# A change to a kernel

A Trainium2 kernel in Tile. Each change is traced through the code before it is run; then its result is given, and at the end why.

## The inputs

From the reference program:

~~~python
D_MODEL = 2048
BATCH = 1
SEQ = 256
DEPTH = 1
N_MEM = 256
D_MIX = D_MODEL
D_CONV = 3 * D_MIX // 8
D_POOL = 3 * D_MIX // 8
D_XATT = D_MIX // 4
CONV_HEAD_DIM = 128
CONV_HEADS = D_CONV // CONV_HEAD_DIM
CONV_WIDTH = 3
POOL_WINDOWS = (2, 4, 8, 16)
POOL_GROUPS = len(POOL_WINDOWS)
POOL_GROUP_DIM = D_POOL // POOL_GROUPS
XATT_HEADS = 4
XATT_HEAD_DIM = D_XATT // XATT_HEADS
D_FF = ((8 * D_MODEL // 3 + 255) // 256) * 256
FFN_CONV_WIDTH = 3
D_IN = 3 * D_CONV + D_POOL + D_XATT
EPS = 1e-6
HEAD_DIM = 128
MIX_WIDTH = D_MODEL
A_HEADS = MIX_WIDTH // (2 * HEAD_DIM)
B_HEADS = MIX_WIDTH // (2 * HEAD_DIM)
A_WIDTH = A_HEADS * HEAD_DIM
B_WIDTH = B_HEADS * HEAD_DIM
DIFF_DIM = HEAD_DIM // 2
IN_WIDTH = 3 * A_WIDTH + 3 * B_WIDTH
DILATED_CONFIGS = ((128, 1), (512, 4), (2048, 16))
ROPE_THETA = 500000.0
ROPE_FRACTION = 4
D_FF_2 = ((-(-8 * D_MODEL // 3) + 255) // 256) * 256
Q_BLOCK = 128
RMS_EPS = 1e-6
SUBLN_EPS = 1e-5
NEG_INF = -1e30
def setup_inputs(seed=0):
    out = dict(first_inputs(seed))
    for name, value in second_inputs(seed + 1).items():
        if name != "x":
            out[name + "_2"] = value
    return out
def setup_inputs(seed=0):
    import zlib
    import numpy as np
    out = dict(_drawn_inputs(seed))
    spreads = {}
    factors = {'g_mem': 8.0,
     'ffn_conv_b': 5.265,
     'norm_attn_2': 2.68,
     'subln_2': 5.867,
     'norm_ffn_2': 4.275,
     'norm_final_2': 2.761}
    for name, (base, spread) in spreads.items():
        noise = np.random.default_rng([zlib.crc32(name.encode()), seed]).standard_normal(out[name].shape)
        drawn = base * np.exp(spread * noise) if base else spread * noise
        out[name] = __import__('jax').numpy.asarray(drawn.astype(out[name].dtype))
    for name, factor in factors.items():
        out[name] = (out[name] * factor).astype(out[name].dtype)
    return out
~~~

## The kernel

This version passes the check below.

~~~python
import math
from contextlib import ExitStack
import numpy as np
import concourse.bass as bass
import concourse.tile as tile
from concourse import mybir
from concourse._compat import with_exitstack
F32 = mybir.dt.float32
F32R = mybir.dt.float32r
I32 = mybir.dt.int32
AF = mybir.ActivationFunctionType
ALU = mybir.AluOpType
AX = mybir.AxisListType
PSUM = bass.MemoryType.PSUM
P = 128
D = 2048
S = 256
KT = D // P
DC = 768
DFF = 5632
FT = DFF // P
PARTS = ((0, 16), (16, 30), (30, 44))
UB = 16
EPS = 1e-6
SUBLN_EPS = 1e-5
WINDOWS = (2, 4, 8, 16)
PAD = 16
POOL_PAIRS = ((0, (0, 1)), (1, (0, 1, 2)), (2, (1, 2)), (3, (3, 4)), (4, (3, 4, 5)), (5, (4, 5)))
LAST_TILES = (12, 18, 13, 19, 14, 20, 15, 21, 16, 22, 23, 17)
GAINS = ("g_mix", "g_mem", "g_ffn", "g_final", "norm_attn_2", "norm_ffn_2", "norm_final_2")
C_CONVW = 16 * len(GAINS)
C_PSCALE = C_CONVW + 18
C_FCW = C_PSCALE + 6
C_FCB = C_FCW + 3 * 2 * FT
C_SUBLN = C_FCB + 2 * FT
NCOL = C_SUBLN + 1
K_IDENT = 0
K_INVK = K_IDENT + P
K_PTBL = K_INVK + 6
K_COSA = K_PTBL + 6 * PAD
K_SINA = K_COSA + S
K_COSB = K_SINA + S
K_SINB = K_COSB + S
K_BIAS = K_SINB + S
NK = K_BIAS + 2 * S
def _rope_table(rot):
    inv = np.float32(500000.0) ** (-np.arange(0, rot, 2, dtype=np.float32) / np.float32(rot))
    ang = inv.astype(np.float32)[:, None] * np.arange(S, dtype=np.float32)[None, :]
    return np.cos(ang), np.sin(ang)
def late_order(ms, ks, late=2):
    ms, ks = list(ms), list(ks)
    if not late:
        return [(m, k) for m in ms for k in ks]
    both = [(m, k) for part in (ks[:-late], ks[-late:]) for m in ms[:2] for k in part]
    return both + [(m, k) for m in ms[2:] for k in ks]
def constants():
    k = np.zeros((P, NK), np.float32)
    k[:, K_IDENT:K_IDENT + P] = np.eye(P, dtype=np.float32)
    for j in range(6):
        for p in range(P):
            w = WINDOWS[(j * P + p) // 192]
            k[p, K_INVK + j] = 1.0 / w
            k[p, K_PTBL + j * PAD:K_PTBL + (j + 1) * PAD] = 1.0 / np.minimum(np.arange(PAD) + 1.0, w)
    c, s = _rope_table(32)
    k[:, K_COSA:K_COSA + S] = 1.0
    k[0:16, K_COSA:K_COSA + S] = c
    k[16:32, K_COSA:K_COSA + S] = c
    k[0:16, K_SINA:K_SINA + S] = -s
    k[16:32, K_SINA:K_SINA + S] = s
    c, s = _rope_table(16)
    k[:, K_COSB:K_COSB + S] = 1.0
    for b in (0, 64):
        k[b:b + 8, K_COSB:K_COSB + S] = c
        k[b + 8:b + 16, K_COSB:K_COSB + S] = c
        k[b:b + 8, K_SINB:K_SINB + S] = -s
        k[b + 8:b + 16, K_SINB:K_SINB + S] = s
    i = np.arange(S)
    d = np.abs(i[:, None] - i[None, :])
    n = (d <= 64).astype(np.float64) + (d % 4 == 0) + (d % 16 == 0)
    bias = np.where(n > 0, np.log(np.maximum(n, 1.0)), -1e30).astype(np.float32)
    k[:, K_BIAS:] = bias.reshape(2, P, S).transpose(1, 0, 2).reshape(P, 2 * S)
    return k
@with_exitstack
def tile_two_blocks(ctx: ExitStack, tc: tile.TileContext, a: dict, out: bass.AP):
    nc = tc.nc
    pool = lambda name, bufs, **kw: ctx.enter_context(tc.tile_pool(name=name, bufs=bufs, **kw))
    cst = pool("cst", 1)
    wraw_p = pool("wraw", 3)
    whi_p = pool("whi", 4)
    wlo_p = pool("wlo", 4)
    big = pool("big", 1)
    t1 = pool("t1", 14)
    qk_p = pool("qk", 6)
    t2 = pool("t2", 4)
    pl_p = pool("pl", 1)
    sm = pool("sm", 4)
    acc_p = pool("acc", 4, space=PSUM)
    s_p = pool("s_ps", 2, space=PSUM)
    m_p = pool("m_ps", 2, space=PSUM)
    kc = cst.tile([P, NK], F32, name="kc")
    vec = cst.tile([P, NCOL], F32, name="vec")
    ones = cst.tile([P, P], F32, name="ones")
    ident = kc[:, K_IDENT:K_IDENT + P]
    X = big.tile([P, KT, S], F32, name="X")
    A = big.tile([P, KT, 2 * S], F32R, name="A")
    def gain(name, kt):
        c = GAINS.index(name) * KT + kt
        return vec[:, c:c + 1]
    def col(c):
        return vec[:, c:c + 1]
    units = []
    posts = {}
    extras = {}
    running = []
    def post(t, fn):
        posts.setdefault(t, []).append(fn)
    def extra(t, fn):
        extras.setdefault(t, []).append(fn)
    def stage(t):
        for g in running[:]:
            if next(g, running) is running:
                running.remove(g)
        for fn in posts.pop(t, ()):
            g = fn()
            if g is not None and next(g, running) is not running:
                running.append(g)
    raws = {}
    halves = {}
    HB = UB * P // 2
    def prefetch(i):
        if i < len(units) and i not in raws:
            src, width, _ = units[i]
            raw = wraw_p.tile([P, UB * P], F32, tag="raw", name=f"raw{i}")
            pieces = 4 if i == 0 else 1
            n = width // pieces
            for q in range(pieces):
                nc.sync.dma_start(raw[:, q * n:(q + 1) * n], src[:, q * n:(q + 1) * n])
            raws[i] = raw
    def split_hi(j):
        i, second = divmod(j, 2)
        c0 = HB * second
        if i >= len(units) or c0 >= units[i][1]:
            return
        n = min(units[i][1] - c0, HB)
        hi = whi_p.tile([P, HB], F32R, tag="hi", name=f"hi{j}")
        nc.scalar.activation(hi[:, :n], raws[i][:, c0:c0 + n], AF.Copy)
        halves[j] = (hi, None)
    def split_lo(j):
        i, second = divmod(j, 2)
        c0 = HB * second
        if i >= len(units) or c0 >= units[i][1]:
            return
        n = min(units[i][1] - c0, HB)
        hi = halves[j][0]
        lo = wlo_p.tile([P, HB], F32R, tag="lo", name=f"lo{j}")
        nc.vector.tensor_tensor(out=lo[:, :n], in0=raws[i][:, c0:c0 + n], in1=hi[:, :n].bitcast(F32), op=ALU.subtract)
        halves[j] = (hi, lo)
    def weights(i, c0, c1):
        j = 2 * i + c0 // HB
        hi, lo = halves[j]
        c = slice(c0 % HB, (c1 - 1) % HB + 1)
        return hi[:, c], lo[:, c]
    def add_unit(src, width, emit):
        units.append((src, width, emit))
        return len(units) - 1
    def ws_units(src, blocks, done, ready=0):
        accs = {}
        for u in range(0, len(blocks), UB):
            part = blocks[u:u + UB]
            def emit(i, q, part=part):
                for b, (m, mov, st, sp) in list(enumerate(part))[4 * q:4 * q + 4]:
                    if st:
                        accs[m] = acc_p.tile([P, 2 * S], F32, tag="acc", name="acc")
                    hi, lo = weights(i, b * P, (b + 1) * P)
                    a, x = accs[m], mov()
                    if not sp:
                        nc.tensor.matmul(a, lhsT=hi, rhs=x, start=st, stop=False)
                    nc.tensor.matmul(a[:, S:], lhsT=lo, rhs=x[:, :S], start=False, stop=False)
                    if sp:
                        nc.tensor.matmul(a, lhsT=hi, rhs=x, start=st, stop=True)
            i = add_unit(src[u // UB], len(part) * P, emit)
            for b, (m, _, _, sp) in enumerate(part):
                if sp:
                    post(max(4 * i + b // 4 + 1, ready), lambda m=m: done(m, accs.pop(m)))
    act_movs = [lambda kt=kt: A[:, kt, :] for kt in range(KT)]
    def full_blocks(ms, movs, late=2):
        n = len(movs)
        return [(m, movs[k], k == 0, k == n - 1) for m, k in late_order(ms, range(n), late)]
    def vs_units(src, act, done, ready=0):
        accs = []
        for g in range(KT // 4):
            def emit(i, b, g=g):
                if g == 0 and b == 0:
                    for _ in range(2):
                        ac = acc_p.tile([P, 512], F32, tag="acc", name="acc")
                        accs.append(ac)
                kt = 4 * g + b
                x = act()[:, kt, :]
                hi, lo = weights(i, b * 512, (b + 1) * 512)
                for t in range(2):
                    xh, xl = x[:, t * P:(t + 1) * P], x[:, S + t * P:S + (t + 1) * P]
                    nc.tensor.matmul(accs[t], lhsT=xh, rhs=hi, start=kt == 0, stop=False)
                    nc.tensor.matmul(accs[t], lhsT=xh, rhs=lo, start=False, stop=False)
                    nc.tensor.matmul(accs[t], lhsT=xl, rhs=hi, start=False, stop=kt == KT - 1)
            i = add_unit(src[g], UB * P, emit)
        for t in range(2):
            post(max(4 * i + 4, ready) + t, lambda t=t: done(t, accs[t]))
    def rsqrt_small(src, n, scale, eps):
        v = sm.tile([P, n], F32, tag=f"rs_v{n}", name="rs_v")
        y = sm.tile([P, n], F32, tag=f"rs_y{n}", name="rs_y")
        t = sm.tile([P, n], F32, tag=f"rs_t{n}", name="rs_t")
        nc.vector.tensor_scalar(out=v, in0=src, scalar1=scale, scalar2=eps, op0=ALU.mult, op1=ALU.add)
        nc.vector.tensor_scalar(out=y.bitcast(I32), in0=v.bitcast(I32), scalar1=-0.5, scalar2=float(0x5F3759DF),
                                op0=ALU.mult, op1=ALU.add)
        for _ in range(3):
            nc.vector.tensor_tensor(out=t, in0=y, in1=y, op=ALU.mult)
            nc.vector.scalar_tensor_tensor(out=t, in0=t, scalar=-0.5, in1=v, op0=ALU.mult, op1=ALU.mult)
            nc.vector.scalar_tensor_tensor(out=y, in0=t, scalar=1.5, in1=y, op0=ALU.add, op1=ALU.mult)
        return y
    class Norm:
        def __init__(self, name, n=KT):
            self.sq = big.tile([P, S], F32, tag="sq", name=f"sq_{name}", bufs=1)
            self.R = big.tile([P, S], F32, tag="R", name=f"R_{name}", bufs=2)
            self.n, self.of = 0, n
        def add(self, x):
            self.n += 1
            if self.n == 1:
                nc.scalar.activation(self.sq, x, AF.Square)
                return
            q = t1.tile([P, S], F32, tag="t", name="sqt")
            nc.scalar.activation(q, x, AF.Square)
            if self.n < self.of:
                nc.gpsimd.tensor_tensor(out=self.sq, in0=self.sq, in1=q, op=ALU.add)
            else:
                self.last = q
        def columns(self, dst):
            for t in range(2):
                x = slice(t * P, (t + 1) * P)
                nc.tensor.matmul(dst[:, t:t + 1], lhsT=self.sq[:, x], rhs=ones[:, 0:1], start=True, stop=False)
                nc.tensor.matmul(dst[:, t:t + 1], lhsT=self.last[:, x], rhs=ones[:, 0:1], start=False, stop=True)
        def sums(self):
            self.ps = m_p.tile([P, 512], F32, tag="m", name="nps")
            self.columns(self.ps)
        def solve(self):
            self.r = rsqrt_small(self.ps[:, 0:2], 2, 1.0 / D, EPS)
            self.dg = t1.tile([P, 2, P], F32, tag="t", name="dg")
            for t in range(2):
                nc.vector.tensor_scalar(out=self.dg[:, t, :], in0=ident, scalar1=self.r[:, t:t + 1], scalar2=None,
                                        op0=ALU.mult)
        def spread(self):
            self.ps2 = m_p.tile([P, 512], F32, tag="m", name="nps2")
            nc.tensor.matmul(self.ps2[:, :S], lhsT=ones, rhs=self.dg.rearrange("p a b -> p (a b)"),
                             start=True, stop=True)
        def keep(self):
            nc.scalar.activation(self.R, self.ps2[:, :S], AF.Copy)
        def at(self, t):
            extra(t + 2, self.sums)
            post(t + 3, self.solve)
            extra(t + 7, self.spread)
            post(t + 8, self.keep)
            return t + 8
    class TwoNorms(Norm):
        def __init__(self, name):
            super().__init__(name)
            self.inner = Norm.__new__(Norm)
            self.inner.sq = big.tile([P, S], F32, tag="sq2", name=f"sq2_{name}", bufs=1)
            self.inner.n, self.inner.of = 0, KT
            self.R1 = self.inner.sq
        def sums(self):
            self.ps = m_p.tile([P, 512], F32, tag="m", name="nps")
            self.columns(self.ps)
            self.inner.columns(self.ps[:, 2:])
        def solve(self):
            r1 = rsqrt_small(self.ps[:, 2:4], 2, 1.0 / D, EPS)
            ms = sm.tile([P, 2], F32, tag="ms", name="ms")
            nc.vector.tensor_tensor(out=ms, in0=self.ps[:, 0:2], in1=r1, op=ALU.mult)
            nc.vector.tensor_tensor(out=ms, in0=ms, in1=r1, op=ALU.mult)
            r2 = rsqrt_small(ms, 2, 1.0 / D, EPS)
            self.r = sm.tile([P, 2], F32, tag="r12", name="r12", bufs=1)
            nc.vector.tensor_tensor(out=self.r, in0=r1, in1=r2, op=ALU.mult)
            self.dg = t2.tile([P, 2, 2, P], F32, tag="t2", name="dg2")
            for n, r in enumerate((self.r, r1)):
                for t in range(2):
                    nc.vector.tensor_scalar(out=self.dg[:, n, t, :], in0=ident, scalar1=r[:, t:t + 1], scalar2=None,
                                            op0=ALU.mult)
        def spread(self):
            self.ps2 = m_p.tile([P, 512], F32, tag="m", name="nps2")
            nc.tensor.matmul(self.ps2, lhsT=ones, rhs=self.dg.rearrange("p n a b -> p (n a b)"), start=True, stop=True)
        def keep(self):
            nc.scalar.activation(self.R, self.ps2[:, :S], AF.Copy)
            nc.scalar.activation(self.R1, self.ps2[:, S:], AF.Copy)
    def put_act(kt, g, x, a):
        hi = a[:, kt, :S]
        nc.vector.tensor_scalar(out=hi, in0=x, scalar1=g, scalar2=None, op0=ALU.mult)
        nc.vector.scalar_tensor_tensor(out=a[:, kt, S:], in0=x, scalar=g, in1=hi.bitcast(F32),
                                       op0=ALU.mult, op1=ALU.subtract)
    def put_pair(hl, src, scale=None):
        h = hl[:, :S]
        if scale is None:
            nc.scalar.activation(h, src, AF.Copy)
            yield
            nc.vector.tensor_tensor(out=hl[:, S:], in0=src, in1=h.bitcast(F32), op=ALU.subtract)
        else:
            nc.scalar.activation(h, src, AF.Copy, scale=scale)
            yield
            nc.vector.scalar_tensor_tensor(out=hl[:, S:], in0=src, scalar=scale, in1=h.bitcast(F32),
                                           op0=ALU.mult, op1=ALU.subtract)
    def whole(acc, dst=None):
        z = t1.tile([P, S], F32, tag="t", name="z")
        nc.scalar.activation(z, acc[:, S:], AF.Copy)
        yield
        nc.vector.tensor_tensor(out=z if dst is None else dst, in0=acc[:, :S], in1=z, op=ALU.add)
        return z if dst is None else dst
    def scaled(acc, R, dst=None):
        z = yield from whole(acc)
        d = z if dst is None else dst
        nc.vector.tensor_tensor(out=d, in0=z, in1=R, op=ALU.mult)
        return d
    def scores(q, k, parts=(slice(0, P),)):
        ps = [s_p.tile([P, 2, S], F32, tag="s", name="s_ps") for _ in parts]
        for t in range(2):
            for c, pp in enumerate(parts):
                nc.tensor.matmul(ps[c][:, t, :], lhsT=q[pp, t * P:(t + 1) * P], rhs=k[pp, :], start=True, stop=True)
        return ps
    def softmax(src, scale, normalise=True):
        mx = sm.tile([P, 2], F32, tag="mx", name="mx")
        nc.vector.tensor_reduce(out=mx, in_=src, op=ALU.max, axis=AX.X, negate=True)
        if scale != 1.0:
            nc.vector.tensor_scalar(out=mx, in0=mx, scalar1=scale, scalar2=None, op0=ALU.mult)
        yield
        p = t2.tile([P, 2, S], F32, tag="t2", name="probs")
        su = sm.tile([P, 2], F32, tag="su", name="su")
        for t in range(2):
            nc.scalar.activation(p[:, t, :], src[:, t, :], AF.Exp, bias=mx[:, t:t + 1], scale=scale,
                                 accum_out=su[:, t:t + 1])
        yield
        rs = sm.tile([P, 2], F32, tag="rsu", name="rsu")
        nc.vector.reciprocal(out=rs, in_=su)
        if normalise:
            for t in range(2):
                nc.scalar.activation(p[:, t, :], p[:, t, :], AF.Copy, scale=rs[:, t:t + 1])
        return p, rs
    def head_times(t0, s0, s1, s2, s3, s4, s5):
        extra(t0, s0)
        post(t0 + 2, s1)
        extra(t0 + 6, s2)
        post(t0 + 8, s3)
        extra(t0 + 9, s4)
        post(t0 + 11, s5)
    def transposed(p):
        ps = m_p.tile([P, 2, S], F32, tag="m", name="pT_ps")
        for j in range(2):
            for t in range(2):
                nc.tensor.transpose(ps[:, j, t * P:(t + 1) * P], p[:, t, j * P:(j + 1) * P], ident)
        return ps
    def kept_t(ps):
        pt = t2.tile([P, 2, S], F32, tag="t2", name="pT")
        nc.scalar.activation(pt, ps, AF.Copy)
        return pt
    stg = big.tile([P, KT + KT * S], F32, tag="stg", name="mem")
    gm = stg[:, :KT]
    mem_t = stg[:, KT:].rearrange("p (k t) -> p k t", k=KT)
    M = big.tile([P, KT, 2 * S], F32R, tag="mix", name="M")
    lam_in = t2.tile([P, 4, 64], F32, tag="t2", name="lam_in")
    def load_mem(k0, k1):
        c = slice(KT + k0 * S if k0 else 0, KT + k1 * S)
        nc.sync.dma_start(stg[:, c], a["mem"][:, c])
    def first_units():
        n = 4 * P
        for i in range(3):
            raws[i] = wraw_p.tile([P, UB * P], F32, tag="raw", name=f"raw{i}")
            for q in range(4):
                load_mem(4 * i + q, 4 * i + q + 1)
                nc.sync.dma_start(raws[i][:, q * n:(q + 1) * n], units[i][0][:, q * n:(q + 1) * n])
        load_mem(12, 16)
        warm = m_p.tile([P, 512], F32, tag="m", name="warm")
        for _ in range(9):
            nc.tensor.matmul(warm[:, :P], lhsT=ones, rhs=ones, start=True, stop=True)
        for j in range(4):
            hi = whi_p.tile([P, HB], F32R, tag="hi", name=f"hi{j}")
            lo = wlo_p.tile([P, HB], F32R, tag="lo", name=f"lo{j}")
            for q in range(2):
                c = slice(q * n, (q + 1) * n)
                r = raws[j // 2][:, (j % 2) * HB + q * n:(j % 2) * HB + (q + 1) * n]
                nc.scalar.activation(hi[:, c], r, AF.Copy)
                mem_act(2 * j + q)
                nc.vector.tensor_tensor(out=lo[:, c], in0=r, in1=hi[:, c].bitcast(F32), op=ALU.subtract)
            halves[j] = (hi, lo)
    def constant_loads():
        nc.sync.dma_start(kc[:, :K_COSA], a["kc"][:, :K_COSA])
        nc.sync.dma_start(vec, a["vec"])
    def x_load(q):
        nc.sync.dma_start(X[:, 4 * q:4 * q + 4, :], a["x"][:, 4 * q:4 * q + 4, :])
    def later_loads():
        nc.sync.dma_start(lam_in.rearrange("p a b -> p (a b)"), a["lam"].partition_broadcast(P))
        nc.sync.dma_start(kc[:, K_COSA:], a["kc"][:, K_COSA:])
    lam = cst.tile([P, 1], F32, name="lam")
    slg = cst.tile([P, 1], F32, name="slg")
    def lambdas():
        pr = t2.tile([P, 2, 64], F32, tag="t2", name="lam_pr")
        li = lam_in.rearrange("p (a b) d -> p a b d", b=2)
        nc.vector.tensor_tensor(out=pr, in0=li[:, :, 0, :], in1=li[:, :, 1, :], op=ALU.mult)
        sl = sm.tile([P, 2], F32, tag="lam_s", name="lam_s", bufs=1)
        nc.vector.tensor_reduce(out=sl, in_=pr, op=ALU.add, axis=AX.X)
        nc.scalar.activation(sl, sl, AF.Exp)
        lam0 = 0.8 - 0.6 * math.exp(-0.3 * 0)
        nc.vector.scalar_tensor_tensor(out=lam, in0=sl[:, 0:1], scalar=lam0, in1=sl[:, 1:2],
                                       op0=ALU.add, op1=ALU.subtract)
        nc.vector.tensor_scalar(out=slg, in0=col(C_SUBLN), scalar1=1.0 - lam0, scalar2=None, op0=ALU.mult)
    n_mem = Norm("mem")
    n_x = Norm("x")
    kqv = {}
    def mem_act(kt):
        put_act(kt, gm[:, kt:kt + 1], mem_t[:, kt, :], M)
    def mem_sq(kt):
        n_mem.add(mem_t[:, kt, :])
    def x_act(kt):
        put_act(kt, gain("g_mix", kt), X[:, kt, :], A)
        n_x.add(X[:, kt, :])
    def new_kqv():
        kqv["t"] = big.tile([P, 12 * S], F32, tag="stg", name="kqv")
    def k_sb(h):
        return kqv["t"][:, h * S:(h + 1) * S]
    def v_sb(t):
        return kqv["t"][:, (4 + 2 * t) * S:(6 + 2 * t) * S]
    def q_sb(h):
        return kqv["t"][:, (8 + h) * S:(9 + h) * S]
    post(1, constant_loads)
    for kt in range(8, KT):
        post((6 if kt < 12 else 10) + kt % 4 // 2, lambda kt=kt: mem_act(kt))
    for kt in range(KT):
        post(4 + kt // 2, lambda kt=kt: mem_sq(kt))
    r_mem = n_mem.at(11)
    post(r_mem, new_kqv)
    mem_mov = [lambda kt=kt: M[:, kt, :] for kt in range(KT)]
    def mem_v_done(t, acc):
        nc.scalar.activation(v_sb(t), acc, AF.Copy, scale=n_mem.r[:, t:t + 1])
    vs_units(a["w_v"], lambda: M, mem_v_done, ready=r_mem)
    ws_units(a["w_k"], full_blocks(range(4), mem_mov), lambda h, acc: scaled(acc, n_mem.R, k_sb(h)), ready=r_mem)
    for q in range(4):
        post(4 * q + 3, lambda q=q: x_load(q))
    post(20, later_loads)
    for kt in range(KT):
        post(14 + kt, lambda kt=kt: x_act(kt))
    post(40, lambdas)
    r_x = n_x.at(29)
    mix = {}
    def new_mix():
        mix["t"] = big.tile([P, KT, 2 * S], F32R, tag="mix", name="mix")
    u_q = len(units)
    assert u_q == 8
    post(4 * u_q, new_mix)
    ws_units(a["w_in"], full_blocks(range(4), act_movs), lambda h, acc: scaled(acc, n_x.R, q_sb(h)), ready=r_x)
    att_scale = 1.0 / math.sqrt(P)
    def xatt_head(h, t0):
        st = {}
        def s0():
            st["s"] = scores(q_sb(h), k_sb(h))[0]
        def s1():
            st["p"], _ = yield from softmax(st["s"], att_scale)
        def s2():
            st["tp"] = transposed(st["p"])
        def s3():
            st["pt"] = kept_t(st["tp"])
        def s4():
            o = m_p.tile([P, 512], F32, tag="m", name="o_ps")
            for j in range(2):
                nc.tensor.matmul(o[:, :S], lhsT=v_sb(j)[:, h * P:(h + 1) * P], rhs=st["pt"][:, j, :],
                                 start=j == 0, stop=j == 1)
            st["o"] = o
        def s5():
            yield from put_pair(mix["t"][:, 12 + h, :], st["o"][:, :S])
        head_times(t0, s0, s1, s2, s3, s4, s5)
    for h in range(4):
        xatt_head(h, 4 * u_q + 12 + 9 * h)
    pooled_hl = {}
    pads = [pl_p.tile([P, PAD + S], F32, name=f"pad{j}") for j in range(3)]
    def clear_pads():
        for t in pads:
            nc.gpsimd.memset(t[:, :PAD], 0.0)
    post(4, clear_pads)
    def pooled(j, acc):
        v, s, o = pads
        lo_w = WINDOWS[(j * P) // 192]
        hi_w = WINDOWS[(j * P + P - 1) // 192]
        yield from scaled(acc, n_x.R, v[:, PAD:])
        yield
        cur, nxt = v, s
        w = 1
        while w < hi_w:
            nc.vector.tensor_tensor(out=nxt[:, PAD:], in0=cur[:, PAD:], in1=cur[:, PAD - w:PAD + S - w], op=ALU.add)
            if lo_w <= w:
                nc.vector.tensor_copy(nxt[0:64, PAD:], cur[0:64, PAD:])
            prev = cur
            cur = nxt
            nxt = o if prev is v else prev
            w *= 2
            if w == 4:
                yield
        sm_t = cur
        yield
        pf = t1.tile([P, S], F32, tag="t", name="pf")
        nc.vector.scalar_tensor_tensor(out=pf, in0=sm_t[:, PAD:], scalar=kc[:, K_INVK + j:K_INVK + j + 1],
                                       in1=v[:, PAD:], op0=ALU.mult, op1=ALU.subtract)
        nc.vector.tensor_tensor(out=pf[:, :PAD], in0=sm_t[:, PAD:2 * PAD],
                                in1=kc[:, K_PTBL + j * PAD:K_PTBL + (j + 1) * PAD], op=ALU.mult)
        nc.vector.tensor_tensor(out=pf[:, :PAD], in0=pf[:, :PAD], in1=v[:, PAD:2 * PAD], op=ALU.subtract)
        pooled_hl[j] = qk_p.tile([P, 2 * S], F32R, tag="qk", name=f"poolHL{j}")
        yield from put_pair(pooled_hl[j], pf)
    ws_units(a["w_in"][4:], full_blocks(range(6), act_movs, 0), pooled, ready=r_x)
    conv = {}
    def conv_z(m, acc):
        i, what = divmod(m, 3)
        z = yield from scaled(acc, n_x.R)
        conv[what] = z
        if what == 1:
            u = conv[0]
            nc.vector.tensor_tensor(out=u, in0=conv[0], in1=z, op=ALU.mult)
            conv["c"] = yield from causal(u, [col(C_CONVW + 3 * i + j) for j in range(3)], None)
        elif what == 2:
            o = t1.tile([P, S], F32, tag="t", name="co")
            nc.vector.tensor_tensor(out=o, in0=conv["c"], in1=z, op=ALU.mult)
            yield from put_pair(mix["t"][:, i, :], o)
    def causal(z, w, b):
        c = t1.tile([P, S], F32, tag="t", name="c")
        if b is None:
            nc.scalar.activation(c, z, AF.Copy, scale=w[2])
        else:
            nc.scalar.activation(c, z, AF.Identity, scale=w[2], bias=b)
        yield
        for s in (1, 2):
            nc.vector.scalar_tensor_tensor(out=c[:, s:], in0=z[:, :S - s], scalar=w[2 - s], in1=c[:, s:],
                                           op0=ALU.mult, op1=ALU.add)
        return c
    ws_units(a["w_in"][10:], full_blocks(range(12), act_movs), conv_z, ready=r_x)
    def pool_out(j, acc):
        z = yield from whole(acc)
        yield from put_pair(mix["t"][:, 6 + j, :], z, scale=col(C_PSCALE + j))
    def conv_or_pool(m, acc):
        return pool_out(m - 18, acc) if m >= 18 else conv_z(m, acc)
    last_blocks = []
    for m in LAST_TILES:
        if m < 18:
            last_blocks += full_blocks([m], act_movs, 0)
        else:
            j, ins = POOL_PAIRS[m - 18]
            last_blocks += [(m, (lambda i=i: pooled_hl[i]), i == ins[0], i == ins[-1]) for i in ins]
    ws_units(a["w_mix"], last_blocks, conv_or_pool, ready=r_x)
    def residual(gname, norm, scaled_to=None):
        def add(dst, m, acc):
            nc.vector.tensor_tensor(out=dst, in0=acc[:, :S], in1=X[:, m, :], op=ALU.add)
            nc.vector.tensor_tensor(out=dst, in0=acc[:, S:], in1=dst, op=ALU.add)
        def twice(m, acc):
            x = t1.tile([P, S], F32, tag="t", name="xr")
            add(x, m, acc)
            nc.vector.tensor_scalar(out=X[:, m, :], in0=x, scalar1=gain("g_final", m), scalar2=None, op0=ALU.mult)
            put_act(m, gain(gname, m), X[:, m, :], A)
            norm.inner.add(x)
            norm.add(X[:, m, :])
        def done(m, acc):
            x = X[:, m, :]
            add(x, m, acc)
            if gname is not None:
                put_act(m, gain(gname, m), x, A)
            if norm is not None:
                norm.add(x)
            if scaled_to is not None:
                nc.vector.tensor_scalar(out=scaled_to()[:, m, :], in0=x, scalar1=gain("norm_final_2", m), scalar2=None,
                                        op0=ALU.mult)
        return twice if isinstance(norm, TwoNorms) else done
    mix_mov = [lambda kt=kt: mix["t"][:, kt, :] for kt in [12, 13, 14, 15] + list(range(6, 12)) + list(range(6))]
    n_f = Norm("ffn")
    ws_units(a["w_out"], full_blocks(range(KT), mix_mov), residual("g_ffn", n_f))
    r_f = n_f.at(4 * len(units))
    hid = {}
    def feed_forward(up, down, gate_val, ready, following):
        u0 = d0 = 0
        for part, (f0, f1) in enumerate(PARTS):
            nt = f1 - f0
            def new_hid():
                hid["t"] = big.tile([P, KT, 2 * S], F32R, tag="mix", name="hid")
            post(max(4 * len(units) + 2, ready), new_hid)
            ws_units(up[u0:], full_blocks(range(2 * f0, 2 * f1), act_movs),
                     lambda m, acc, f0=f0: gate_val(m, acc, f0), ready=ready)
            u0 += 2 * nt
            movs = [lambda k=k: hid["t"][:, k, :] for k in range(nt)]
            last = part == len(PARTS) - 1
            ws_units(down[d0:], full_blocks(range(KT), movs), following if last else residual(None, None))
            d0 += nt
    gv = {}
    def conv_gate(m, acc, f0):
        f, is_val = divmod(m, 2)
        ch = f + FT * is_val
        z = yield from scaled(acc, n_f.R)
        c = yield from causal(z, [col(C_FCW + 3 * ch + j) for j in range(3)], col(C_FCB + ch))
        yield from glu(c, is_val, f - f0)
    def glu(c, is_val, k):
        if not is_val:
            s = t1.tile([P, S], F32, tag="t", name="silu")
            nc.scalar.activation(s, c, AF.Silu)
            gv[k] = s
        else:
            yield
            o = t1.tile([P, S], F32, tag="t", name="hid")
            nc.vector.tensor_tensor(out=o, in0=gv.pop(k), in1=c, op=ALU.mult)
            yield from put_pair(hid["t"][:, k, :], o)
    n_a = TwoNorms("attn")
    feed_forward(a["w_up"], a["w_down"], conv_gate, r_f, residual("norm_attn_2", n_a))
    r_a = n_a.at(4 * len(units))
    vv = {}
    def new_vv():
        vv["t"] = big.tile([P, 2, D], F32, tag="stg", name="vv")
        mix["t"] = big.tile([P, KT, 2 * S], F32R, tag="mix", name="y")
        for c in (K_COSA, K_COSB, K_SINA, K_SINB):
            nc.vector.tensor_tensor(out=kc[:, c:c + S], in0=kc[:, c:c + S], in1=n_a.R, op=ALU.mult)
    def scale_x(kt):
        nc.vector.tensor_tensor(out=X[:, kt, :], in0=X[:, kt, :], in1=n_a.R1, op=ALU.mult)
    post(r_a, new_vv)
    for kt in range(KT):
        post(r_a + 2 + kt, lambda kt=kt: scale_x(kt))
    def keep_v(base):
        def done(t, acc):
            nc.scalar.activation(vv["t"][:, t, base:base + 512], acc, AF.Copy, scale=n_a.r[:, t:t + 1])
        return done
    qk = {}
    def rope(kind):
        np_ = 32 if kind == "a" else P
        cc, ss = (K_COSA, K_SINA) if kind == "a" else (K_COSB, K_SINB)
        half = 16 if kind == "a" else 8
        mask = list(range(32))
        for i in range(half):
            mask[i], mask[i + half] = i + half, i
        def done(m, acc):
            u = yield from whole(acc)
            h, is_k = divmod(m, 2)
            if not is_k:
                qk[kind, h] = qk_p.tile([P, 2, S], F32, tag="qk", name="qk")
            z = qk[kind, h][:, is_k, :]
            w = t1.tile([P, S], F32, tag="t", name="rw")
            nc.vector.stream_shuffle(w[:np_, :], u[:np_, :], mask=mask)
            nc.vector.tensor_tensor(out=z, in0=u, in1=kc[:, cc:cc + S], op=ALU.mult)
            yield
            nc.vector.tensor_tensor(out=w[:np_, :], in0=w[:np_, :], in1=kc[:np_, ss:ss + S], op=ALU.mult)
            nc.vector.tensor_tensor(out=z[:np_, :], in0=z[:np_, :], in1=w[:np_, :], op=ALU.add)
        return done
    def head_a(h, t0):
        st = {}
        def s0():
            st["s"] = scores(qk["a", h][:, 0, :], qk["a", h][:, 1, :])[0]
        def s1():
            b = t2.tile([P, 2, S], F32, tag="t2", name="sb")
            nc.vector.scalar_tensor_tensor(out=b.rearrange("p a b -> p (a b)"), in0=st["s"].rearrange("p a b -> p (a b)"),
                                           scalar=P ** -0.5, in1=kc[:, K_BIAS:], op0=ALU.mult, op1=ALU.add)
            st["p"], _ = yield from softmax(b, 1.0)
        def s2():
            st["tp"] = transposed(st["p"])
        def s3():
            st["pt"] = kept_t(st["tp"])
        def s4():
            o = m_p.tile([P, 512], F32, tag="m", name="o_ps")
            for j in range(2):
                nc.tensor.matmul(o[:, :S], lhsT=vv["t"][:, j, h * P:(h + 1) * P], rhs=st["pt"][:, j, :],
                                 start=j == 0, stop=j == 1)
            st["o"] = o
        def s5():
            yield from put_pair(mix["t"][:, h, :], st["o"][:, :S])
        head_times(t0, s0, s1, s2, s3, s4, s5)
    def head_b(h, t0):
        st = {}
        def s0():
            st["s"] = scores(qk["b", h][:, 0, :], qk["b", h][:, 1, :], (slice(0, 64), slice(64, P)))
        def s1():
            first, second = softmax(st["s"][0], 0.125, False), softmax(st["s"][1], 0.125, False)
            for _ in range(2):
                next(first)
                next(second)
                yield
            (p0, r0), (p1, r1) = [value_of(g) for g in (first, second)]
            rl = sm.tile([P, 2], F32, tag="rl", name="rl")
            nc.vector.tensor_scalar(out=rl, in0=r1, scalar1=lam[:, 0:1], scalar2=None, op0=ALU.mult)
            for t in range(2):
                nc.scalar.activation(p1[:, t, :], p1[:, t, :], AF.Copy, scale=rl[:, t:t + 1])
            yield
            for t in range(2):
                nc.vector.scalar_tensor_tensor(out=p0[:, t, :], in0=p0[:, t, :], scalar=r0[:, t:t + 1],
                                               in1=p1[:, t, :], op0=ALU.mult, op1=ALU.subtract)
            st["p"] = p0
        def s2():
            st["tp"] = transposed(st["p"])
        def s3():
            st["pt"] = kept_t(st["tp"])
        def s4():
            o = m_p.tile([P, 2, P], F32, tag="m", name="o_ps")
            for t in range(2):
                for j in range(2):
                    nc.tensor.matmul(o[:, t, :], lhsT=st["pt"][:, j, t * P:(t + 1) * P],
                                     rhs=vv["t"][:, j, (8 + h) * P:(9 + h) * P], start=j == 0, stop=j == 1)
            st["o"] = o
        def s5():
            y = t1.tile([P, 2, P], F32, tag="t", name="y")
            sq = t1.tile([P, 2, P], F32, tag="t", name="ysq")
            su = sm.tile([P, 2], F32, tag="ysu", name="ysu")
            for t in range(2):
                nc.scalar.activation(sq[:, t, :], st["o"][:, t, :], AF.Square, accum_out=su[:, t:t + 1])
            yield
            r = rsqrt_small(su, 2, 1.0 / P, SUBLN_EPS)
            for t in range(2):
                nc.scalar.activation(y[:, t, :], st["o"][:, t, :], AF.Copy, scale=r[:, t:t + 1])
            st["y"] = y
        def s6():
            yt = m_p.tile([P, 512], F32, tag="m", name="yT_ps")
            for t in range(2):
                nc.tensor.transpose(yt[:, t * P:(t + 1) * P], st["y"][:, t, :], ident)
            st["yt"] = yt
        def s7():
            yield from put_pair(mix["t"][:, 8 + h, :], st["yt"][:, :S], scale=slg)
        head_times(t0, s0, s1, s2, s3, s4, s5)
        extra(t0 + 14, s6)
        post(t0 + 16, s7)
    def value_of(g):
        try:
            next(g)
        except StopIteration as e:
            return e.value
    for c in range(2):
        vs_units(a["w_vb"][4 * c:], lambda: A, keep_v(1024 + 512 * c), ready=r_a)
    t0 = 4 * len(units) + 11
    for h in range(8):
        head_b(h, t0 + 11 * h)
    ws_units(a["w_qkb"], full_blocks(range(16), act_movs), rope("b"))
    for c in range(2):
        vs_units(a["w_va"][4 * c:], lambda: A, keep_v(512 * c))
    t0 = 4 * len(units) + 11
    for h in range(8):
        head_a(h, t0 + 8 * h)
    ws_units(a["w_qka"], full_blocks(range(16), act_movs), rope("a"))
    n_g = Norm("ffn2")
    y_mov = [lambda kt=kt: mix["t"][:, kt, :] for kt in range(KT)]
    ws_units(a["w_out_2"], full_blocks(range(KT), y_mov[8:]), residual(None, None))
    ws_units(a["w_out_2"][8:], full_blocks(range(KT), y_mov[:8]), residual("norm_ffn_2", n_g))
    r_g = n_g.at(4 * len(units))
    def gate_up(m, acc, f0):
        f, is_val = divmod(m, 2)
        z = yield from scaled(acc, n_g.R)
        yield from glu(z, is_val, f - f0)
    n_e = Norm("end")
    end = {}
    def new_end():
        end["t"] = big.tile([P, KT, S], F32, tag="stg", name="end")
    post(4 * len(units), new_end)
    feed_forward(a["w_gu_2"], a["w_down_2"], gate_up, r_g, residual(None, n_e, lambda: end["t"]))
    def finish():
        n_e.sums()
        n_e.solve()
        n_e.spread()
        n_e.keep()
        o = end["t"]
        for engine, k0, k1, R in ((nc.vector, 0, 1, n_e.ps2[:, :S]), (nc.gpsimd, 12, 14, n_e.R), (nc.vector, 1, 3, n_e.R),
                                  (nc.vector, 3, 6, n_e.R), (nc.gpsimd, 14, 16, n_e.R), (nc.vector, 6, 9, n_e.R),
                                  (nc.vector, 9, 12, n_e.R)):
            x = o[:, k0:k1, :]
            engine.tensor_tensor(out=x, in0=x, in1=R.unsqueeze(1).to_broadcast([P, k1 - k0, S]), op=ALU.mult)
            nc.sync.dma_start(out[:, k0:k1, :], x)
    def emit_all():
        nc.vector.memset(ones, 1.0)
        first_units()
        n = len(units)
        for t in range(4 * n):
            i, q = divmod(t, 4)
            if q == 0:
                prefetch(i + 3)
            if q == 2:
                split_hi(2 * i + 4)
            stage(t)
            if q == 0 and i:
                split_lo(2 * i + 2)
                split_hi(2 * i + 3)
            elif q == 1 and i:
                split_lo(2 * i + 3)
            units[i][2](i, q)
            for fn in extras.pop(t, ()):
                fn()
        t = 4 * n
        while posts or extras or running:
            stage(t)
            for fn in extras.pop(t, ()):
                fn()
            t += 1
        finish()
    with tc.manual_schedule():
        emit_all()
def _blocks(w, order):
    k, n = w.shape
    b = w.reshape(k // P, P, n // P, P)
    return b[np.array([r for r, _ in order]), :, np.array([c for _, c in order]), :]
def _units(blocks):
    n = -len(blocks) % UB
    if n:
        blocks = np.concatenate([blocks, np.zeros((n, P, P), blocks.dtype)])
    return np.ascontiguousarray(blocks.reshape(-1, UB, P, P).transpose(0, 2, 1, 3)).reshape(-1, P, UB * P)
def _rows(w):
    return np.ascontiguousarray(w.reshape(KT, P, -1).transpose(1, 0, 2))
def _moving(w):
    n = w.shape[1] // 512
    return np.ascontiguousarray(w.reshape(4, 4, P, n, 512).transpose(3, 0, 2, 1, 4)).reshape(-1, P, 4 * 512)
def _cols(w, cols, rows=None, late=2):
    rows = range(w.shape[0] // P) if rows is None else rows
    return _units(_blocks(w, [(r, c) for c, r in late_order(cols, rows, late)]))
def _layout(i):
    f = {k: np.asarray(v) for k, v in i.items()}
    a = {}
    vec = [f[n].reshape(KT, P).T for n in GAINS]
    vec.append(f["conv_w"][0].reshape(3, 6, P).transpose(2, 1, 0).reshape(P, 18))
    vec.append(f["pool_scale"][0].reshape(6, P).T)
    vec.append(f["ffn_conv_w"][0].reshape(3, 2 * FT, P).transpose(2, 1, 0).reshape(P, 6 * FT))
    vec.append(f["ffn_conv_b"][0].reshape(2 * FT, P).T)
    vec.append(f["subln_2"].reshape(1, P).T)
    a["vec"] = np.ascontiguousarray(np.concatenate(vec, axis=1))
    a["kc"] = constants()
    a["lam"] = np.ascontiguousarray(f["lambda_qk_2"].reshape(256))
    a["x"] = _rows(f["x"][0].T)
    a["mem"] = np.concatenate([f["g_mem"].reshape(KT, P).T, _rows(f["mem"][0].T).reshape(P, -1)], axis=1)
    w_kv = f["w_kv"][0]
    a["w_k"] = _cols(w_kv, range(4))
    a["w_v"] = _moving(w_kv[:, 512:])
    conv = [c + 6 * t for c in range(6) for t in (1, 2, 0)]
    a["w_in"] = np.concatenate([_cols(f["w_in"][0], c, late=late) for c, late in (
        (range(24, 28), 2), (range(18, 24), 0), (conv[:12], 2))])
    pw = np.zeros((DC, DC), np.float32)
    for g in range(4):
        pw[192 * g:192 * g + 192, 192 * g:192 * g + 192] = f["pool_w"][0, g]
    a["w_mix"] = _units(np.concatenate([
        _blocks(f["w_in"][0], [(k, conv[m]) for k in range(KT)]) if m < 18 else
        _blocks(pw, [(i, m - 18) for i in POOL_PAIRS[m - 18][1]]) for m in LAST_TILES]))
    a["w_out"] = _cols(f["w_out"][0], range(KT), [12, 13, 14, 15] + list(range(6, 12)) + list(range(6)))
    def up(w):
        return np.concatenate([_cols(w, [c for t in range(f0, f1) for c in (t, FT + t)]) for f0, f1 in PARTS])
    def down(w):
        return np.concatenate([_cols(w, range(KT), range(f0, f1)) for f0, f1 in PARTS])
    a["w_up"] = up(f["w_up"][0])
    a["w_down"] = down(f["w_down"][0])
    w2 = f["w_in_2"][0]
    a["w_va"] = _moving(w2[:, 2048:3072])
    a["w_qka"] = _cols(w2, [c for h in range(8) for c in (h, 8 + h)])
    a["w_vb"] = _moving(w2[:, 5120:])
    a["w_qkb"] = _cols(w2, [c for h in range(8) for c in (24 + h, 32 + h)])
    a["w_out_2"] = np.concatenate([_cols(f["w_out_2"][0], range(KT), r) for r in (range(8, 16), range(8))])
    a["w_gu_2"] = up(np.concatenate([f["w_gate_2"][0], f["w_up_2"][0]], axis=1))
    a["w_down_2"] = down(f["w_down_2"][0])
    return a
def kernel(**inputs):
    import concourse.bacc as _bacc
    from concourse.bass_utils import run_bass_kernel_spmd as _run
    arrays = _layout(inputs)
    nc = _bacc.Bacc("TRN2", target_bir_lowering=False, num_devices=1)
    aps = {k: nc.dram_tensor(f"in_{k}", v.shape, mybir.dt.from_np(v.dtype), kind="ExternalInput").ap()
           for k, v in arrays.items()}
    out = nc.dram_tensor("out_0", (P, KT, S), F32, kind="ExternalOutput").ap()
    with tile.TileContext(nc) as tc:
        tile_two_blocks(tc, aps, out)
    r = _run(nc, [{f"in_{k}": v for k, v in arrays.items()}], core_ids=[0])
    return np.ascontiguousarray(r.results[0]["out_0"].transpose(2, 1, 0).reshape(1, S, D))
~~~

## The check

Each version is built for the chip and then run in the instruction-level simulator with its race detector on. The run must end, and the outputs must be finite and agree with the reference within bounds. A version can fail by a data race, a semaphore race, a deadlock, NaN or inf, wrong values, a read of memory that it has not written, or a refusal by the build. The simulator fills memory that was never written with NaN and refuses most reads of bytes that still belong to an earlier tile. Tile gives a tile its slot at its first write; tiles of one tag take their slots in the order in which the code first writes them, while other ready work may be reordered; a deadlock over slots is found when the kernel is built.

## Change 1, to the kernel above

~~~diff
--- before.py
+++ after.py
@@ -163,6 +163,12 @@
     def add_unit(src, width, emit):
         units.append((src, width, emit))
         return len(units) - 1
+    def product(acc, hi, lo, x, first, last):
+        if not last:
+            nc.tensor.matmul(acc, lhsT=hi, rhs=x, start=first, stop=False)
+        nc.tensor.matmul(acc[:, S:], lhsT=lo, rhs=x[:, :S], start=False, stop=False)
+        if last:
+            nc.tensor.matmul(acc, lhsT=hi, rhs=x, start=False, stop=True)
     def ws_units(src, blocks, done, ready=0):
         accs = {}
         for u in range(0, len(blocks), UB):
@@ -172,12 +178,7 @@
                     if st:
                         accs[m] = acc_p.tile([P, 2 * S], F32, tag="acc", name="acc")
                     hi, lo = weights(i, b * P, (b + 1) * P)
-                    a, x = accs[m], mov()
-                    if not sp:
-                        nc.tensor.matmul(a, lhsT=hi, rhs=x, start=st, stop=False)
-                    nc.tensor.matmul(a[:, S:], lhsT=lo, rhs=x[:, :S], start=False, stop=False)
-                    if sp:
-                        nc.tensor.matmul(a, lhsT=hi, rhs=x, start=st, stop=True)
+                    product(accs[m], hi, lo, mov(), st, sp)
             i = add_unit(src[u // UB], len(part) * P, emit)
             for b, (m, _, _, sp) in enumerate(part):
                 if sp:
@@ -186,23 +187,25 @@
     def full_blocks(ms, movs, late=2):
         n = len(movs)
         return [(m, movs[k], k == 0, k == n - 1) for m, k in late_order(ms, range(n), late)]
+    def vs_unit(src, act, g, accs):
+        def emit(i, b):
+            if g == 0 and b == 0:
+                for _ in range(2):
+                    ac = acc_p.tile([P, 512], F32, tag="acc", name="acc")
+                    accs.append(ac)
+            kt = 4 * g + b
+            x = act()[:, kt, :]
+            hi, lo = weights(i, b * 512, (b + 1) * 512)
+            for t in range(2):
+                xh, xl = x[:, t * P:(t + 1) * P], x[:, S + t * P:S + (t + 1) * P]
+                nc.tensor.matmul(accs[t], lhsT=xh, rhs=hi, start=kt == 0, stop=False)
+                nc.tensor.matmul(accs[t], lhsT=xh, rhs=lo, start=False, stop=False)
+                nc.tensor.matmul(accs[t], lhsT=xl, rhs=hi, start=False, stop=kt == KT - 1)
+        return add_unit(src, UB * P, emit)
     def vs_units(src, act, done, ready=0):
         accs = []
         for g in range(KT // 4):
-            def emit(i, b, g=g):
-                if g == 0 and b == 0:
-                    for _ in range(2):
-                        ac = acc_p.tile([P, 512], F32, tag="acc", name="acc")
-                        accs.append(ac)
-                kt = 4 * g + b
-                x = act()[:, kt, :]
-                hi, lo = weights(i, b * 512, (b + 1) * 512)
-                for t in range(2):
-                    xh, xl = x[:, t * P:(t + 1) * P], x[:, S + t * P:S + (t + 1) * P]
-                    nc.tensor.matmul(accs[t], lhsT=xh, rhs=hi, start=kt == 0, stop=False)
-                    nc.tensor.matmul(accs[t], lhsT=xh, rhs=lo, start=False, stop=False)
-                    nc.tensor.matmul(accs[t], lhsT=xl, rhs=hi, start=False, stop=kt == KT - 1)
-            i = add_unit(src[g], UB * P, emit)
+            i = vs_unit(src[g], act, g, accs)
         for t in range(2):
             post(max(4 * i + 4, ready) + t, lambda t=t: done(t, accs[t]))
     def rsqrt_small(src, n, scale, eps):
@@ -218,10 +221,10 @@
             nc.vector.scalar_tensor_tensor(out=y, in0=t, scalar=1.5, in1=y, op0=ALU.add, op1=ALU.mult)
         return y
     class Norm:
-        def __init__(self, name, n=KT):
-            self.sq = big.tile([P, S], F32, tag="sq", name=f"sq_{name}", bufs=1)
+        def __init__(self, name, tag="sq"):
+            self.sq = big.tile([P, S], F32, tag=tag, name=f"sq_{name}", bufs=1)
             self.R = big.tile([P, S], F32, tag="R", name=f"R_{name}", bufs=2)
-            self.n, self.of = 0, n
+            self.n, self.of = 0, KT
         def add(self, x):
             self.n += 1
             if self.n == 1:
@@ -370,9 +373,9 @@
         for i in range(3):
             raws[i] = wraw_p.tile([P, UB * P], F32, tag="raw", name=f"raw{i}")
             for q in range(4):
-                load_mem(4 * i + q, 4 * i + q + 1)
+                if i != 1:
+                    load_mem(2 * i + q, 2 * i + q + 1)
                 nc.sync.dma_start(raws[i][:, q * n:(q + 1) * n], units[i][0][:, q * n:(q + 1) * n])
-        load_mem(12, 16)
         warm = m_p.tile([P, 512], F32, tag="m", name="warm")
         for _ in range(9):
             nc.tensor.matmul(warm[:, :P], lhsT=ones, rhs=ones, start=True, stop=True)
@@ -383,7 +386,8 @@
                 c = slice(q * n, (q + 1) * n)
                 r = raws[j // 2][:, (j % 2) * HB + q * n:(j % 2) * HB + (q + 1) * n]
                 nc.scalar.activation(hi[:, c], r, AF.Copy)
-                mem_act(2 * j + q)
+                if j < 2:
+                    mem_act(2 * j + q)
                 nc.vector.tensor_tensor(out=lo[:, c], in0=r, in1=hi[:, c].bitcast(F32), op=ALU.subtract)
             halves[j] = (hi, lo)
     def constant_loads():
@@ -408,7 +412,7 @@
                                        op0=ALU.add, op1=ALU.subtract)
         nc.vector.tensor_scalar(out=slg, in0=col(C_SUBLN), scalar1=1.0 - lam0, scalar2=None, op0=ALU.mult)
     n_mem = Norm("mem")
-    n_x = Norm("x")
+    n_x = Norm("x", "sq2")
     kqv = {}
     def mem_act(kt):
         put_act(kt, gm[:, kt:kt + 1], mem_t[:, kt, :], M)
@@ -426,24 +430,43 @@
     def q_sb(h):
         return kqv["t"][:, (8 + h) * S:(9 + h) * S]
     post(1, constant_loads)
-    for kt in range(8, KT):
-        post((6 if kt < 12 else 10) + kt % 4 // 2, lambda kt=kt: mem_act(kt))
+    post(5, lambda: load_mem(8, 12))
+    post(13, lambda: load_mem(12, 16))
+    for kt in range(4, KT):
+        post(2 + 7 * (kt // 4 - 1) + kt % 4 // 2, lambda kt=kt: mem_act(kt))
     for kt in range(KT):
-        post(4 + kt // 2, lambda kt=kt: mem_sq(kt))
-    r_mem = n_mem.at(11)
+        post(4 + kt, lambda kt=kt: mem_sq(kt))
+    r_mem = n_mem.at(19)
     post(r_mem, new_kqv)
-    mem_mov = [lambda kt=kt: M[:, kt, :] for kt in range(KT)]
     def mem_v_done(t, acc):
         nc.scalar.activation(v_sb(t), acc, AF.Copy, scale=n_mem.r[:, t:t + 1])
-    vs_units(a["w_v"], lambda: M, mem_v_done, ready=r_mem)
-    ws_units(a["w_k"], full_blocks(range(4), mem_mov), lambda h, acc: scaled(acc, n_mem.R, k_sb(h)), ready=r_mem)
+    k_accs, v_accs = [], []
+    for g in range(4):
+        vs_unit(a["w_v"][g], lambda: M, g, v_accs)
+        def emit(i, b, g=g):
+            kt = 4 * g + b
+            if kt == 0:
+                for _ in range(2):
+                    ac = acc_p.tile([P, 2 * S], F32, tag="acc", name="acc")
+                    k_accs.append(ac)
+                for _ in range(2):
+                    ac = s_p.tile([P, 2 * S], F32, tag="s", name="acc_s")
+                    k_accs.append(ac)
+            for m in range(4):
+                hi, lo = weights(i, (4 * b + m) * P, (4 * b + m + 1) * P)
+                product(k_accs[m], hi, lo, M[:, kt, :], kt == 0, kt == KT - 1)
+        i = add_unit(a["w_k"][g], UB * P, emit)
+    for t in range(2):
+        post(4 * i + t, lambda t=t: mem_v_done(t, v_accs[t]))
+    for h in range(4):
+        post(4 * i + 4 + h // 2, lambda h=h: scaled(k_accs[h], n_mem.R, k_sb(h)))
     for q in range(4):
-        post(4 * q + 3, lambda q=q: x_load(q))
-    post(20, later_loads)
+        post(4 * q + 9, lambda q=q: x_load(q))
+    post(25, later_loads)
     for kt in range(KT):
-        post(14 + kt, lambda kt=kt: x_act(kt))
+        post(17 + kt, lambda kt=kt: x_act(kt))
     post(40, lambdas)
-    r_x = n_x.at(29)
+    r_x = n_x.at(32)
     mix = {}
     def new_mix():
         mix["t"] = big.tile([P, KT, 2 * S], F32R, tag="mix", name="mix")
@@ -821,7 +844,7 @@
     a["x"] = _rows(f["x"][0].T)
     a["mem"] = np.concatenate([f["g_mem"].reshape(KT, P).T, _rows(f["mem"][0].T).reshape(P, -1)], axis=1)
     w_kv = f["w_kv"][0]
-    a["w_k"] = _cols(w_kv, range(4))
+    a["w_k"] = _units(_blocks(w_kv, [(k, m) for k in range(KT) for m in range(4)]))
     a["w_v"] = _moving(w_kv[:, 512:])
     conv = [c + 6 * t for c in range(6) for t in (1, 2, 0)]
     a["w_in"] = np.concatenate([_cols(f["w_in"][0], c, late=late) for c, late in (
~~~

### Trace

1. The hunks in order.
   - `product` is factored out of the `ws_units` emit: the same three matmuls, on one accumulator bank.
   - `vs_unit` is factored out of `vs_units`.
   - `Norm.__init__` takes a tag; its count is always KT.
   - `first_units` loads mem rows 0..7 only, beside raw0 and raw2, and runs `mem_act` for 0..3.
   - `n_x` moves to tag "sq2".
   - The mem/K/V section now alternates V and K units, holds two K accumulators in tag "s", and has new post times.
   - The `w_k` host layout becomes k-major.

2. `product`. Does the last matmul lose a flag? Before, it had `start=st`; now it has `start=False`. They differ only for a block that is both first and last. The `full_blocks` lists have at least 8 entries, and each entry of `POOL_PAIRS` has two or three. In the K emit first is `kt == 0` and last is `kt == 15`. So the first matmul on each bank is always the full 512-column one with `start=True`, ahead of the lo matmul on `a[:, S:]`. The flags that reach the engine are unchanged.

3. Unit numbering. The loop over g adds V0,K0,V1,K1,V2,K2,V3,K3 as units 0..7, so `assert u_q == 8` holds and `i` ends at 7. For weight order, `_blocks` lists (k, m) with m fastest and `_units` packs 16 blocks, so unit g has block 4b+m = (row 4g+b, column m). The emit reads `(4 * b + m) * P`. Trip g=0, b=0, m=0 reads columns 0..127 of half 0. Trip g=2, b=2, m=1 reads block 9, columns 128..255 of half 1, and uses M row 10. Trip g=3, b=3, m=3 reads block 15 and uses row 15. Host and kernel agree.

4. Mem rows. `load_mem(2 * i + q, 2 * i + q + 1)` gives rows 0..3 for i=0 and 4..7 for i=2. The first slice starts at 0 and so carries `gm`. Rows 8..11 are posted at 5 and rows 12..15 at 13.
   - `mem_act`: 0..3 in `first_units`, 4..7 at t=2,3, 8..11 at 9,10, 12..15 at 16,17.
   - Matmul readers of M: rows 0..3 from t=0, 4..7 from t=8, 8..11 from 16, 12..15 from 24.
   - `mem_sq(kt)` at 4+kt: row 8 at 12, row 12 at 16, row 15 at 19.

   Every read comes after its write in emission order, and Tile supplies the waits. No unwritten byte is read.

5. Does the Sync queue, now with mem and x loads between weight prefetches, close a cycle? `prefetch(4)` at t=4 needs raw1's splits, which `first_units` emits and which wait on no later mem load. `prefetch(5)` at t=8 needs hi5 (t=4) and lo5 (t=5). `prefetch(6)` at t=12 needs lo7, emitted at t=9 on Vector behind `mem_act(8)`, and that needs the load posted at 5, which stands ahead of `prefetch(6)`. The load at 13 precedes `mem_act(12)` at 16; `prefetch(7)` at t=16 needs only unit 4's splits, lo9 emitted at t=13. Each DMA waits on work that depends only on earlier DMAs.

6. PSUM slots. Tag "acc" has 4: v0,v1 first written at t=0, k0,k1 at t=4. Tag "s" has 2: k2,k3. Tag "m" has 2, so the total is 8 banks, unchanged. q0,q1 are first written at t=32 and need v0,v1, which `mem_v_done` reads at 28 and 29. q2 starts at unit 10, t=40; q3 at 44. They need k0,k1, read by `whole` at 32 and 33. The first scores tile in "s" is at t=44; k2,k3 are drained at 33 and 34. No acc tile waits on a release that the PE stream places behind it. Each open accumulation group has its own bank, so the zero-region rule of the Trainium skill's PSUM page (a first matmul clears the has_written bits of the whole bank on its quadrants) harms no neighbour.

7. Mem norm. `n_mem.at(19)`: sums at 21 after the last square at 19, solve 22, spread 26, keep 27. V's last matmul is at t=27 (unit 6), and `mem_v_done` at 28 reads `n_mem.r` from 22. K's last matmul is at 31, and its drain reads `n_mem.R` at 33. `ident` comes from the load at 1. Constants and scale factors are in place.

8. Tag "stg": kqv replaces mem. Could a late mem read be overtaken? `new_kqv` runs at 27; the first write is at 28. The last mem readers are `mem_act(15)` at 17 and `mem_sq(15)` at 19, so the release precedes the write. Tag "mix": M is last read at t=31, and the new tile is made at 32 with its first write after t=44.

9. Tag "sq2". `n_x.sq` is written from t=17 while `n_mem.sq` is still in use until 21, hence two tags. The later holder is `TwoNorms` inner.sq, first written in the last down projection of block one; `n_x.sq` is last read by sums at 34. The shapes are equal, with one buffer. "R" has two: `n_mem.R` and `n_x.R`; `n_f.R` comes long after `n_mem.R`'s last read. `TwoNorms` calls `super().__init__(name)` and gets "sq". The removed parameter n has no caller.

10. X path. `x_load(q)` at 9,13,17,21; `x_act(4q)` at 17,21,25,29, so each follows its load; vec arrived at 1. The last `x_act` is staged at 32, before unit 8's emission in that step. `n_x.at(32)`: sums 34, solve 35, spread 39, keep 40. The q drains have `ready=40`; `keep` was posted at 40 before them, and the multiply with R falls at 41. Head 0's scores at 44 follow. `lam_in` loads at 25 and is read at 40.

11. Tag "t" (14 slots): `n_mem.last` lives from 19 to 21 and `dg` from 22 to 26, while about one square tile per step passes. In that window far fewer than 14 tiles are born, so no ring wait reaches back onto its own successor. Small tag rs_y2 has 4 slots; `n_mem.r` is done by 29 and the next solve is at 35. SBUF does not grow.

12. Weighing. The riskiest new access is the pair of K accumulators in tag "s"; `post(4 * i + 4 + h // 2, ...)` drains them around 33 and 34, ten steps before `scores`. The k-major layout is closed by `[(k, m) for k in range(KT) for m in range(4)]`. No fault was met; the version should build, run and agree with the reference.

Verdict before the run: it passes the check (chance of passing: 92 in 100).

### Result

The version passed the check.

## Why change 1 passed

A near version deadlocked:

~~~text
DeadlockException: Deadlock detected!
Tile sq_x_106 (needed by I-428, InstActivation from kernel.py::231) is waiting for a slot of tag 'sq' of pool 'big' (bufs=1); all of that tag's slots are held by sq_mem_104.
Tile raw9_551 (needed by I-552, InstDMACopy from kernel.py::137) is waiting for a slot of tag 'raw' of pool 'wraw' (bufs=3); all of that tag's slots are held by raw6_343, raw7_399, raw8_466.
If the tiles on a line above must be live at the same time, raise bufs= for their tag or give some of them another tag.
  line 883, in kernel: with tile.TileContext(nc) as tc:
~~~

From that version to this one:

~~~diff
--- before.py
+++ after.py
@@ -222,8 +222,8 @@
         return y
     class Norm:
-        def __init__(self, name, n=KT):
-            self.sq = big.tile([P, S], F32, tag="sq", name=f"sq_{name}", bufs=1)
+        def __init__(self, name, tag="sq"):
+            self.sq = big.tile([P, S], F32, tag=tag, name=f"sq_{name}", bufs=1)
             self.R = big.tile([P, S], F32, tag="R", name=f"R_{name}", bufs=2)
-            self.n, self.of = 0, n
+            self.n, self.of = 0, KT
         def add(self, x):
             self.n += 1
@@ -413,5 +413,5 @@
         nc.vector.tensor_scalar(out=slg, in0=col(C_SUBLN), scalar1=1.0 - lam0, scalar2=None, op0=ALU.mult)
     n_mem = Norm("mem")
-    n_x = Norm("x")
+    n_x = Norm("x", "sq2")
     kqv = {}
     def mem_act(kt):
@@ -439,5 +439,4 @@
     r_mem = n_mem.at(19)
     post(r_mem, new_kqv)
-    mem_mov = [lambda kt=kt: M[:, kt, :] for kt in range(KT)]
     def mem_v_done(t, acc):
         nc.scalar.activation(v_sb(t), acc, AF.Copy, scale=n_mem.r[:, t:t + 1])
~~~

The easiest place to break was the overlap of two norms. `post(17 + kt, lambda kt=kt: x_act(kt))` makes the x norm's first Square at t=17. `post(4 + kt, lambda kt=kt: mem_sq(kt))` keeps the mem norm squaring until t=19, and `sums` reads `n_mem.sq` at t=21. For those steps both `sq` tiles are live. `n_x = Norm("x", "sq2")`, with `tag=tag` in `Norm.__init__`, gives each its own slot.

The near version had `tag="sq"`, `bufs=1`, for both. Its message names `sq_x_106`, needed by an InstActivation, waiting for the slot held by `sq_mem_104`. The release needs the Squares of `mem_sq(14)` and `mem_sq(15)`, emitted at t=18 and 19 on the same Scalar queue, behind the blocked Square, and the GpSimd add into `n_mem.sq` and the matmuls that follow them.

The `raw9_551` line is likely a consequence: raw6's first split, hi12, is emitted at t=18, also behind the Square, so raw6 is never released for `prefetch(9)`.

The deciding rule, that a new tile waits while all slots of its tag are held, comes from the message. "sq2" is free here: its other user, `TwoNorms`, first writes it in block one's last down projection, long after `n_x.sums` at t=34.

On a chip. No chip run of this version is shown, and a pass in the simulator leaves that open.

The trace in hindsight. The forecast was right. Step 9 decided it: `n_x.sq` is written from t=17 while `n_mem.sq` is in use until 21, "hence two tags", and "sq2" is free until `TwoNorms`. It did not spell out the Scalar-queue cycle that one tag would cause; the near run supplies that.

Step 6 is false in "q0,q1 are first written at t=32". `late_order` puts 14 blocks of m=0 first, so q1 starts at block 14 of unit 8, q=3, t=35; only q0 starts at 32. Its conclusion stands, since `mem_v_done` reads v0 and v1 at 28 and 29.

The other counts hold on recount. The pass settles, for the build and simulator, the doubts in steps 5, 6 and 11 about the Sync queue, PSUM slots and "t" ring.

To carry over. When a change makes two accumulations overlap in time, compare the first write of the later tile with the last write and read of the earlier one; if they share a one-slot tag and the earlier tile's remaining writes or reads need work that sits behind that first write on one engine whose order `tc.manual_schedule()` fixes, the build deadlocks.
